# A change to a kernel

A Trainium2 kernel in raw Bass. Each change is traced through the code before it is run; then its result is given, and at the end why.

## The inputs

From the reference program:

~~~python
D_MODEL = 2048
BATCH = 1
SEQ = 256
DEPTH = 1
ATTN_HEADS = 16
ATTN_HEAD_DIM = 128
ATTN_W = ATTN_HEADS * ATTN_HEAD_DIM
SSM_HEADS = 32
SSM_HEAD_DIM = 64
SSM_W = SSM_HEADS * SSM_HEAD_DIM
MIX_W = ATTN_W + SSM_W
SSM_GROUPS = 8
SSM_HEADS_PER_GROUP = SSM_HEADS // SSM_GROUPS
SSM_STATE = 128
CONV_WIDTH = 5
CONV_DIM = SSM_W + 2 * SSM_GROUPS * SSM_STATE
CHUNK = 128
IN_W = 3 * ATTN_W + SSM_W + CONV_DIM + 2 * SSM_HEADS
DILATED_PATTERNS = ((128, 1), (512, 4), (2048, 16))
BLK = 64
NUM_BUCKETS = 32
MAX_DISTANCE = 1024
NEG_INF = -1e30
D_FF = 4 * D_MODEL
EPS = 1e-6
kernel_name = "hybrid_dilated_attn_ssd_block"
_drawn_inputs = setup_inputs
def setup_inputs(seed: int = 0) -> dict:
    key = jax.random.key(seed)
    ks = jax.random.split(key, 20)
    f32 = jnp.float32
    nrm = lambda k, shape, s: jax.random.normal(k, shape, f32) * s
    dt0 = jnp.exp(jax.random.uniform(ks[8], (DEPTH, 2, SSM_HEADS), f32,
                                     math.log(1e-3), math.log(1e-1)))
    return {
        "x": nrm(ks[0], (BATCH, SEQ, D_MODEL), 1.0),
        "norm_mix_g": 1.0 + nrm(ks[1], (DEPTH, D_MODEL), 0.02),
        "w_in": nrm(ks[2], (DEPTH, D_MODEL, IN_W), D_MODEL ** -0.5),
        "q_norm_g": 1.0 + nrm(ks[3], (DEPTH, ATTN_HEAD_DIM), 0.02),
        "k_norm_g": 1.0 + nrm(ks[4], (DEPTH, ATTN_HEAD_DIM), 0.02),
        "rel_bias": nrm(ks[5], (NUM_BUCKETS, ATTN_HEADS), 0.5),
        "conv_w": nrm(ks[6], (DEPTH, CONV_WIDTH, CONV_DIM), CONV_WIDTH ** -0.5),
        "conv_b": nrm(ks[7], (DEPTH, CONV_DIM), 0.01),
        "dt_bias": dt0 + jnp.log(-jnp.expm1(-dt0)),
        "a_log": jnp.log(jax.random.uniform(ks[9], (DEPTH, 2, SSM_HEADS), f32, 1.0, 16.0)),
        "d_skip": 1.0 + nrm(ks[10], (DEPTH, SSM_HEADS), 0.1),
        "ssd_norm_g": 1.0 + nrm(ks[11], (DEPTH, SSM_W), 0.02),
        "w_out": nrm(ks[12], (DEPTH, MIX_W, D_MODEL), MIX_W ** -0.5),
        "norm_mlp_g": 1.0 + nrm(ks[13], (DEPTH, D_MODEL), 0.02),
        "w_up": nrm(ks[14], (DEPTH, D_MODEL, D_FF), D_MODEL ** -0.5),
        "w_down": nrm(ks[15], (DEPTH, D_FF, D_MODEL), D_FF ** -0.5),
    }
def setup_inputs(seed=0):
    import zlib
    import numpy as np
    out = dict(_drawn_inputs(seed))
    spreads = {}
    factors = {'norm_mix_g': 2.921,
     'q_norm_g': 8.0,
     'k_norm_g': 8.0,
     'conv_b': 5.512,
     'ssd_norm_g': 4.533,
     'norm_mlp_g': 3.404}
    for name, (base, spread) in spreads.items():
        noise = np.random.default_rng([zlib.crc32(name.encode()), seed]).standard_normal(out[name].shape)
        drawn = base * np.exp(spread * noise) if base else spread * noise
        out[name] = __import__('jax').numpy.asarray(drawn.astype(out[name].dtype))
    for name, factor in factors.items():
        out[name] = (out[name] * factor).astype(out[name].dtype)
    return out
~~~

## The kernel

This version passes the check below. Parts that the changes do not touch are left out, as marked.

~~~python
import math
from contextlib import ExitStack
import numpy as np
import concourse.bass as bass
from concourse import mybir
P = 128
SEQ, D_MODEL, D_FF = 256, 2048, 8192
HEADS, HEAD_DIM = 16, 128
SSM_HEADS, SSM_DIM, GROUPS = 32, 64, 8
PER_GROUP = SSM_HEADS // GROUPS
CONV_DIM = 4096
TAPS = 5
IN_W = 12352
BUCKETS = 32
EPS = 1e-6
PATTERNS = ((128, 1), (512, 4), (2048, 16))
TT = SEQ // P
UNIT = 512
KT = 16
CH = 8
KC = KT // CH
RING = 4
DVE_CHUNKS = (3, 7)
POOL_CHUNKS = tuple(j for j in range(CH) if j not in DVE_CHUNKS)
WIN = 3 * CH
LEAD = 3
# ... lines 27 to 32 stand in the diff
    max_exact = nb // 2
    n = np.abs(rel)
    nf = np.maximum(n, 1).astype(np.float32)
    large = max_exact + (np.log(nf / np.float32(max_exact)) / np.float32(math.log(1024 / max_exact))
                         * np.float32(nb - max_exact)).astype(np.int32)
    return (rel > 0) * nb + np.where(n < max_exact, n, np.minimum(large, nb - 1))
def bias_constants():
    rel = np.arange(512) - (SEQ - 1)
    table = np.zeros((BUCKETS + 1, 512), np.float32)
    table[t5_bucket(rel), np.arange(512)] = 1.0
    count = sum(((np.abs(rel) <= window // 2) & (rel % step == 0)).astype(int) for window, step in PATTERNS)
    table[BUCKETS] = np.where(count > 0, np.log(np.maximum(count, 1)), -1e30)
    return table
def build(nc, x, norm_mix_g, w_in, q_norm_g, k_norm_g, rel_bias, conv_w, conv_b, dt_bias, a_log,
# ... lines 47 to 60 left out
    with ctx:
# ... lines 62 to 65 left out
        def place(name, shape, dt=f32, at=None):
            size = 4 * int(np.prod(shape[1:]))
            offset = top[0] if at is None else at
            if at is None:
                top[0] += (size + 31) // 32 * 32
                assert top[0] <= end, (name, top[0], end)
            return nc.alloc_sbuf_tensor_at(name, shape, dt, offset=offset)
# ... lines 73 to 105 left out
        def at_of(cursor, size):
            offset = cursor[0]
            cursor[0] += size
            return offset
        lo1 = [cat_base + 32768]
        dt_raw = place("dt_raw", [P, KT, 64], at=at_of(lo1, 4096))
        dt_hi = place("dt_hi", [P, KT, 64], f32r, at=at_of(lo1, 4096))
        dt_lo = place("dt_lo", [P, KT, 64], f32r, at=at_of(lo1, 4096))
        lo2 = [cat_base + 32768]
        gate_t = place("gate_t", [P, 2, SEQ], at=at_of(lo2, 2048))
        gate = place("gate", [P, 2, SEQ], at=at_of(lo2, 2048))
        gate_sq = place("gate_sq", [P, 2, SEQ], at=at_of(lo2, 2048))
        xtok = place("xtok", [P, TT, SEQ], at=at_of(lo2, 2048))
        mean_sq = place("mean_sq", [P, SEQ], at=at_of(lo2, 1024))
        log_ms = place("log_ms", [P, SEQ], at=at_of(lo2, 1024))
        rnorm = place("rnorm", [P, SEQ], at=at_of(lo2, 1024))
        newton = place("newton", [P, SEQ], at=at_of(lo2, 1024))
        gate_n = gate_t
# ... lines 124 to 131 stand in the diff
        lo3 = [cat_base]
        conv = place("conv", [P, 4, SEQ], at=at_of(lo3, 4096))
        conv_t = place("conv_t", [P, 4, SEQ], at=at_of(lo3, 4096))
        xbc = place("xbc", [P, 4, SEQ], at=at_of(lo3, 4096))
        lo4 = [cat_base + 32768 + 16384]
        dtv = {n: place("dt_" + n, [64, SEQ], at=at_of(lo4, 1024))
               for n in ("v", "e", "r", "z", "z2", "p", "soft", "a")}
        prefix = place("prefix", [64, TT, P + 1], at=at_of(lo4, 1088))
        dt_rows = place("dt_rows", [64, 5, P], at=at_of(lo4, 2560))
        dtcol = place("dtcol", [64, 8], at=at_of(lo4, 64))
        one_row = place("one_row", [64, P], at=at_of(lo4, 512))
        qk_n = [place(n, [P, TT, UNIT], at=cat_base + 32768 * i + 12288) for i, n in enumerate(("q_n", "k_n"))]
        att = [phase]
        sq_tmp = place("sq_tmp", [P, TT, UNIT], at=at_of(att, 4096))
        v_tok = place("v_tok", [P, TT, UNIT], at=at_of(att, 4096))
        qkT = place("qkT", [P, 4, 2, SEQ], at=at_of(att, 8192))
        bias_t = [place(f"bias_t{i}", [P, ROW], at=at_of(att, 4 * ROW)) for i in range(2)]
        prob = [place(f"prob{i}", [P, TT, SEQ], at=at_of(att, 2048)) for i in range(2)]
        probT = place("probT", [P, TT, SEQ], at=at_of(att, 2048))
        soft = place("soft", [P, 2, 4, TT], at=at_of(att, 64))
# ... lines 152 to 154 left out
        acc = place("acc", [P, 4, TT, UNIT], at=at_of(mlp, 16384))
        sq_junk = place("sq_junk", [P, UNIT], at=at_of(mlp, 2048))
        relu_t = place("relu_t", [P, 4, SEQ], at=at_of(mlp, 4096))
        relu_sq = place("relu_sq", [P, 4, SEQ], at=at_of(mlp, 4096))
        ssum = place("ssum", [P, TT, 4], at=at_of(mlp, 32))
        inv_ms = place("inv_ms", [P, 3, TT], at=at_of(mlp, 32))
# ... lines 161 to 167 left out
        def sem(name):
            return ctx.enter_context(nc.semaphore(name))
        raw_in = [sem(f"raw_in{j}") for j in range(CH)]
        hi_ready, lo_pool, lo_dve, chunk_used = sem("hi_ready"), sem("lo_pool"), sem("lo_dve"), sem("chunk_used")
        x_in_s = [sem(f"x_in{t}") for t in range(TT)]
        rows_in, relw_in, col_in, dtw_in, dskip_in = (sem(n) for n in (
            "rows_in", "relw_in", "col_in", "dtw_in", "dskip_in"))
        consts, pool_masks = sem("consts"), sem("pool_masks")
        x_sq, x_sq_dve, x_ms, x_rs, x_scaled, x_scaled_act = (sem(n) for n in (
            "x_sq", "x_sq_dve", "x_ms", "x_rs", "x_scaled", "x_scaled_act"))
        params_t, params_ready, rel_done, rel_copied, rel_stored = (sem(n) for n in (
            "params_t", "params_ready", "rel_done", "rel_copied", "rel_stored"))
        xt_done, xg_ready, xh_ready, xl_ready = (sem(n) for n in ("xt_done", "xg_ready", "xh_ready", "xl_ready"))
        dt_hi_ready, dt_lo_ready, dt_done, dt_act, dt_step, dt_tok, decay_stored = (sem(n) for n in (
            "dt_hi_ready", "dt_lo_ready", "dt_done", "dt_act", "dt_step", "dt_tok", "decay_stored"))
# ... lines 183 to 189 stand in the diff
            "x_transposed", "xtok_ready", "cb_done", "cb_masked"))
        gated, gate_squared, norm_summed, ln_ready, rn_ready, newton_step, normed, ssd_hi, ssd_lo = (sem(n) for n in (
            "gated", "gate_squared", "norm_summed", "ln_ready", "rn_ready", "newton_step", "normed", "ssd_hi", "ssd_lo"))
        z_tanh, z_ready = sem("z_tanh"), sem("z_ready")
        qk_sq, qk_ss, qk_ms, qk_rs, qk_normed, v_copied = (sem(n) for n in (
            "qk_sq", "qk_ss", "qk_ms", "qk_rs", "qk_normed", "v_copied"))
        bias_in = [sem(f"bias_in{i}") for i in range(2)]
        qk_transposed, qkT_ready, scores, logits, neg_max, probs, recip, p_normed = (sem(n) for n in (
            "qk_transposed", "qkT_ready", "scores", "logits", "neg_max", "probs", "recip", "p_normed"))
        p_transposed, pT_ready, pv_done, att_hi, att_lo = (sem(n) for n in (
            "p_transposed", "pT_ready", "pv_done", "att_hi", "att_lo"))
        xres_in, added, squared_mid, mid_step = sem("xres_in"), sem("added"), sem("squared_mid"), sem("mid_step")
        relu_done, relu_squared, hid_hi_s, hid_lo_s, down_added, out_stored = (sem(n) for n in (
# ... lines 203 to 215 left out
        def _(sp):
            def load(U, j, pieces):
                if positive(U):
                    wait_low(sp, U - 1, j)
                at = 0
                for src in pieces:
                    n = src.shape[-1]
                    sp.dma_start(raw[j][:, :, at:at + n], src).then_inc(raw_in[j], 16 * len_of[len(pieces)])
                    at += n
            len_of = {1: 3, 3: 1}
            def in_cols(j, c0, n=UNIT):
                return w_in_v[:, KC * j:KC * (j + 1), ds(c0, n)]
            def ssd_window(w, m):
                for s in range(WIN):
                    r, j = divmod(s, CH)
                    if r < 2:
                        g = 2 * w + r
                        load(3 * w + r, j, [in_cols(j, COL_X + 256 * g, 256), in_cols(j, COL_B + 128 * g, 128),
                                            in_cols(j, COL_C + 128 * g, 128)])
# ... lines 235 to 255 stand in the diff
                    sp.wait_ge(logits, 4 * g + h + 1)
                    sp.dma_start(bias_t[h % 2][:, :].rearrange("p (o j) -> p o j", o=1),
                                 rel_tiles[:, ds(4 * g + h, 1), :]).then_inc(bias_in[h % 2], 16)
            def att_window(a, m, g):
                for s in range(WIN):
                    r, j = divmod(s, CH)
                    load(12 + 3 * a + r, j, [in_cols(j, (COL_Q, COL_K, COL_V)[r] + UNIT * a)])
                    if m is not None:
                        decay_loads(s, None, m)
                    if g is not None:
                        load_bias(s, g)
            sp.dma_start(x_in[:, 0, :].rearrange("p (n c) -> p n c", c=UNIT), x_v[:, 0]).then_inc(x_in_s[0], 16)
            ssd_window(0, None)
            with sp.Fori(1, 4) as w:
                ssd_window(w, w - 1)
            sp.wait_ge(rel_stored, 32)
            att_window(0, 3, None)
            with sp.Fori(1, 4) as a:
                att_window(a, None, a - 1)
            for n in range(8):
                slab = 1 - n // 4
                for j in range(CH):
# ... lines 278 to 281 left out
                    if s == 12:
                        sp.wait_ge(chunk_used, CH * MIX_UNITS)
                        for t in range(TT):
                            sp.dma_start(xres[:, :, t, :], x_v[:, t]).then_inc(xres_in, 16)
# ... lines 286 to 293 left out
            with sp.Fori(1, 4) as q:
                mlp_quarter(q)
            for n in range(4):
                sp.wait_ge(down_added, 4 * 3 + n + 1)
                for t in range(TT):
                    sp.dma_start(out_v[:, t, n, :], acc[:, n, t, :]).then_inc(out_stored, 16)
            sp.wait_ge(out_stored, 16 * 4 * TT)
# ... lines 301 to 355 left out
        def _(act):
# ... lines 357 to 369 left out
            act.dma_start(dskip_all[:, :], d_skip[0:1, :].broadcast_to([P, SSM_HEADS])).then_inc(dskip_in, 16)
# ... lines 371 to 388 left out
            def xbc_copy(G, i):
                act.wait_ge(chunk_used, 24 * G_pair(G, i) + CH * (i + 1))
                if not isinstance(G, int) or G > 1:
                    act.wait_ge(conv_step, 20 * (G - 1))
                act.wait_ge(consts, 8)
                act.activation(conv_in[:, i, :, 2:2 + SEQ], tiles(i), ACT.Copy).then_inc(xbc_in, 1)
            def G_pair(G, i):
                return (G - i) // 2 if isinstance(G, int) else pair_of[0]
            pair_of = [None]
            def z_tanh_of(m):
                act.wait_ge(chunk_used, 24 * (m + 1))
                act.wait_ge(gated, 2 * m + 1)
# ... lines 401 to 427 stand in the diff
                        act.activation(rnorm[:, :], log_ms[:, :], ACT.Exp, scale=-0.5).then_inc(rn_ready, 1)
                        act.wait_ge(normed, G + 1)
                        for c in range(2):
                            ins = act.activation(cat_hi[:, ds(KT + 2 * G + c, 1), :], gate_n[:, c:c + 1, :], ACT.Copy,
                                                 scale=parB[:, ds(96 + 2 * G + c, 1)])
                        ins.then_inc(ssd_hi, 1)
            def qk_square(n, a):
                i = n_parity[0]
                act.wait_ge(chunk_used, 24 * (4 + a) + CH * (i + 1))
                if positive(n):
                    act.wait_ge(qk_ss, n)
                act.activation(sq_tmp[:, :, :], bank_pair(i), ACT.Square).then_inc(qk_sq, 1)
# ... lines 440 to 444 left out
            def att_slot(s, g):
                for h in range(4):
                    H = 4 * g + h
                    if s == 6 + 4 * h:
                        act.wait_ge(neg_max, H + 1)
                        for t in range(TT):
                            ins = act.activation(prob[h % 2][:, t, :], prob[h % 2][:, t, :], ACT.Exp,
                                                 bias=soft[:, h % 2, 1, t:t + 1], accum_out=soft[:, h % 2, 2, t:t + 1])
                        ins.then_inc(probs, 1)
                    if s == 8 + 4 * h:
                        act.wait_ge(p_transposed, H + 1)
                        act.activation(probT[:, :, :], M1.rearrange("p (t s) -> p t s", t=2), ACT.Copy)\
                            .then_inc(pT_ready, 1)
                    if s == 10 + 4 * h:
                        act.wait_ge(pv_done, H + 1)
                        act.activation(cat_hi[:, ds(H, 1), :], M1[:, 0:SEQ].rearrange("p (o s) -> p o s", o=1),
# ... lines 461 to 470 left out
            act.activation(dtcol[:, 2:3], dtcol[:, 1:2], ACT.Exp).then_inc(dt_act, 1)
            for s in range(CH - LEAD, WIN):
# ... lines 473 to 476 left out
                if s == 7:
                    act.wait_ge(dt_step, 2)
                    act.activation(dtv["e"][:, :], dtv["e"][:, :], ACT.Exp, scale=-1.0).then_inc(dt_act, 1)
                if s == 8:
                    act.wait_ge(rel_stored, 16)
                    act.dma_start(rel_tiles.rearrange("p h j -> h p j"),
                                  bass.AP(rel_rows.tensor, P - 1, [[512, HEADS], [-1, P], [1, ROW]]))\
                        .then_inc(rel_stored, 16)
                if s == 11:
                    act.wait_ge(dt_step, 20)
                    act.dma_start(decay_rows[0:32, :].rearrange("h (c s) -> h c s", c=TT),
                                  prefix[0:32, :, 1:P + 1]).then_inc(decay_stored, 16)
                    act.dma_start(decay_rows[32:64, :].rearrange("h (c s) -> h c s", c=TT),
                                  prefix[32:64, :, 0:P]).then_inc(decay_stored, 16)
                if s == 10:
# ... lines 492 to 497 stand in the diff
                    if s == 2:
                        z_tanh_of(m)
                    ssd_slot(s, m)
                    if s == 10:
                        pair_of[0] = w
                        xbc_copy(2 * w, 0)
                    if s == 18:
                        pair_of[0] = w
                        xbc_copy(2 * w + 1, 1)
            def att_window(a, m, g):
                for s in range(WIN):
                    high_ahead(12 + 3 * a, s)
# ... lines 510 to 516 stand in the diff
                        att_slot(s, g)
                    if s == 10:
                        n_parity[0] = 0
                        qk_square(2 * a, a)
                    if s == 18:
                        n_parity[0] = 1
                        qk_square(2 * a + 1, a)
            with act.Fori(1, 4) as w:
                ssd_window(w, w - 1)
            att_window(0, 3, None)
            with act.Fori(1, 4) as a:
                att_window(a, None, a - 1)
            for n in range(8):
# ... lines 530 to 572 left out
        def _(dve):
            tt_, ts_, stt_ = dve.tensor_tensor, dve.tensor_scalar, dve.scalar_tensor_tensor
            dve.sem_inc(gated, 1)
            dve.sem_inc(att_lo, 1)
            dve.sem_inc(logits, 2)
# ... lines 578 to 586 left out
            dve.tensor_copy(parA[:, :], M0[:, 0:P]).then_inc(params_ready, 1)
            dve.tensor_copy(parB[:, :], M0[:, P:P + 114]).then_inc(params_ready, 1)
            dve.wait_ge(params_ready, 2)
            ts_(parA[:, :], parA[:, :], 0.5, None, ALU.mult).then_inc(params_ready, 1)
            ts_(parB[:, 0:64], parB[:, 0:64], 0.5, None, ALU.mult).then_inc(params_ready, 1)
            ts_(parB[:, 96:112], parB[:, 96:112], 0.5, None, ALU.mult).then_inc(params_ready, 1)
            ts_(gqk[:, :], parB[:, 112:113], parB[:, 113:114], 1.0 / math.sqrt(HEAD_DIM), ALU.mult, ALU.mult)\
                .then_inc(params_ready, 1)
            dve.wait_ge(dskip_in, 16)
            for i in range(2):
                dve.tensor_copy(dskip[64 * i:64 * i + 64, :], dskip_all[64 * i:64 * i + 64, i:SSM_HEADS:2])\
                    .then_inc(params_ready, 1)
            def x_gain(R, g0):
# ... lines 600 to 605 left out
                gain = parB[:, g0 + KC * r:g0 + KC * r + KC].rearrange("p (t o) -> p t o", o=1)\
                    .broadcast_to([P, KC, SEQ])
                tt_(xg[R % 2][:, :, :], (M0, M1)[R % 2].rearrange("p (t s) -> p t s", t=KC), gain, ALU.mult)\
                    .then_inc(xg_ready, 1)
            def x_low(R):
                r = R % 8
                dve.wait_ge(xh_ready, R + 1)
                tt_(actT_lo[:, KC * r:KC * r + KC, :], xg[R % 2][:, :, :],
                    actT_hi[:, KC * r:KC * r + KC, :].bitcast(f32), ALU.subtract).then_inc(xl_ready, 1)
            def low(U, j):
                i = j % RING
                dve.wait_ge(hi_ready, CH * U + j + 1)
                tt_(w_lo[i][:, :, :], raw[j][:, :, :], w_hi[i][:, :, :].bitcast(f32), ALU.subtract).then_inc(lo_dve, 1)
            def low_ahead(U0, s):
# ... lines 620 to 628 stand in the diff
                        (0, 0, 0, f), (0, 1, 2, f), (0, 1, 1, f), (1, 0, 0, b), (1, 0, 2, b), (1, 1, 1, b))):
# ... lines 630 to 636 stand in the diff
                    ins = stt_(w[:, k0:k1, :], w[:, k0:k1, :], tokp[:, src, ds(col, 1)], cbm[:, k0:k1, :],
                               ALU.mult, ALU.mult)
                ins.then_inc(scaled, 1)
                dve.wait_ge(scaled, H + 1)
                tt_(w[:, 0:6:5, :], w[:, 0:3:2, :], w[:, 3:6:2, :], ALU.add).then_inc(mix_ready, 1)
            def convolve(G, i, taps):
                dve.wait_ge(xbc_in, G + 1)
                for k in taps:
                    for c in range(4):
                        tile = 2 * G + c if c < 2 else (16 + G if c == 2 else 24 + G)
                        wt = parA[:, ds(32 * k + tile, 1)] if k < 4 else parB[:, ds(tile, 1)]
                        src = conv_in[:, i, c, k:k + SEQ]
                        if k == 0:
                            ts_(conv[:, c, :], src, wt, parB[:, ds(32 + tile, 1)], ALU.mult, ALU.add)\
                                .then_inc(conv_step, 1)
                        else:
                            dve.wait_ge(conv_step, 20 * G + 4 * (k - 1) + c + 1)
                            stt_(conv[:, c, :], src, wt, conv[:, c, :], ALU.mult, ALU.add).then_inc(conv_step, 1)
            def silu(G):
                dve.wait_ge(conv_tanh, G + 1)
                stt_(xbc[:, :, :], conv_t[:, :, :], 1.0, conv[:, :, :], ALU.add, ALU.mult).then_inc(xbc_ready, 1)
            def mask_cb(G):
                dve.wait_ge(cb_done, G + 1)
                cb = M1.rearrange("p (t l) -> p t l", l=P)
                for k0, k1, b in ((0, 2, 0), (2, 3, 3), (3, 4, 0), (4, 6, 2)):
# ... lines 662 to 668 stand in the diff
                ins.then_inc(m0_free, 1)
                dve.wait_ge(m0_free, G + 2)
                dve.wait_ge(z_ready, pair_of[0] + 1)
                tt_(gate[:, :, :], gate_t[:, :, :], zs[:, 2 * i:2 * i + 2, :], ALU.mult).then_inc(gated, 1)
            pair_of = [None]
            def group_norm(G):
                dve.wait_ge(norm_summed, G + 1)
                ts_(mean_sq[:, :], M1[:, 0:SEQ], 1.0 / (4 * 256), EPS, ALU.mult, ALU.add).then_inc(m1_free, 1)
                dve.wait_ge(rn_ready, G + 1)
                stt_(newton[:, :], rnorm[:, :], -0.5, rnorm[:, :], ALU.mult, ALU.mult).then_inc(newton_step, 1)
                dve.wait_ge(newton_step, 3 * G + 1)
                dve.wait_ge(m1_free, G + 2)
                tt_(newton[:, :], newton[:, :], mean_sq[:, :], ALU.mult).then_inc(newton_step, 1)
                dve.wait_ge(newton_step, 3 * G + 2)
                stt_(rnorm[:, :], newton[:, :], 1.5, rnorm[:, :], ALU.add, ALU.mult).then_inc(newton_step, 1)
                dve.wait_ge(newton_step, 3 * G + 3)
                rb = rnorm[:, :].rearrange("p (o s) -> p o s", o=1).broadcast_to([P, 2, SEQ])
                tt_(gate_n[:, :, :], gate[:, :, :], rb, ALU.mult).then_inc(normed, 1)
                dve.wait_ge(normed, G + 1)
                dve.wait_ge(ssd_hi, G + 1)
                for c in range(2):
                    k = ds(KT + 2 * G + c, 1)
                    ins = stt_(cat_lo[:, k, :], gate_n[:, c:c + 1, :], parB[:, ds(96 + 2 * G + c, 1)],
                               cat_hi[:, k, :].bitcast(f32), ALU.mult, ALU.subtract)
                ins.then_inc(ssd_lo, 1)
# ... lines 694 to 727 stand in the diff
                dve.wait_ge(qk_sq, n + 1)
                sq = sq_tmp[:, :, :].rearrange("p t (h e) -> p (t h) e", e=HEAD_DIM)
                dve.tensor_reduce(qk_s[:, 0, :], sq, axis=AX.X, op=ALU.add).then_inc(qk_ss, 1)
                dve.wait_ge(qk_ss, n + 1)
                ts_(qk_s[:, 1, :], qk_s[:, 0, :], 1.0 / HEAD_DIM, EPS, ALU.mult, ALU.add).then_inc(qk_ms, 1)
            def qk_norm(n, i, a):
                dve.wait_ge(qk_rs, n + 1)
                if positive(4 * a):
                    dve.wait_ge(qk_transposed, 4 * a)
                rs = qk_s[:, 2, :].rearrange("p (h o) -> p h o", o=1).broadcast_to([P, 8, HEAD_DIM])
                tt_(qk_n[i][:, :, :].rearrange("p t (h e) -> p (t h) e", e=HEAD_DIM),
                    bank_pair(i).rearrange("p t (h e) -> p (t h) e", e=HEAD_DIM), rs, ALU.mult).then_inc(qk_normed, 1)
            def att_slot(s, g):
                for h in range(4):
                    H = 4 * g + h
                    i = h % 2
                    if s == h + 1:
                        dve.wait_ge(qk_transposed, H + 1)
                        ts_(qkT[:, h, 0, :], (M0, M1)[i][:, 0:SEQ], gqk[:, 0:1], None, ALU.mult)
                        dve.tensor_copy(qkT[:, h, 1, :], (M0, M1)[i][:, SEQ:2 * SEQ]).then_inc(qkT_ready, 1)
                    if s == 5 + 4 * h:
                        dve.wait_ge(scores, H + 1)
# ... lines 750 to 757 left out
                        dve.wait_ge(logits, H + 3)
                        ts_(soft[:, i, 1, :], soft[:, i, 0, :], -1.0, None, ALU.mult).then_inc(neg_max, 1)
                    if s == 6 + 4 * h:
                        dve.wait_ge(probs, H + 1)
                        dve.reciprocal(soft[:, i, 3, :], soft[:, i, 2, :]).then_inc(recip, 1)
                        dve.wait_ge(recip, H + 1)
# ... lines 764 to 766 left out
                    if s == 10 + 4 * h:
                        dve.wait_ge(att_hi, H + 1)
                        tt_(cat_lo[:, ds(H, 1), :], M1[:, 0:SEQ].rearrange("p (o s) -> p o s", o=1),
                            cat_hi[:, ds(H, 1), :].bitcast(f32), ALU.subtract).then_inc(att_lo, 1)
# ... lines 771 to 814 left out
                    ts_(dt_rows[B, c, :], prefix[B, c, 0:P], -1.0, None, ALU.mult)
                    dve.tensor_copy(dt_rows[:, 3 + c, :], soft_dt[:, P * c:P * (c + 1)])
                ts_(dt_rows[F, 2, :], prefix[F, 0, 1:P + 1], -1.0, prefix[F, 0, P:P + 1], ALU.mult, ALU.add)
                then_step(ts_(dt_rows[B, 2, :], prefix[B, 1, 0:P], -1.0, prefix[B, 0, P:P + 1], ALU.mult, ALU.subtract))
            def dt_tokens():
                dve.wait_ge(dt_tok, 1)
                dve.tensor_copy(tokp[:, :, :].rearrange("p a h -> p (a h)"), M1[:, 0:320]).then_inc(m1_free, 1)
            for s in range(CH - LEAD, WIN):
                low_ahead(0, s)
                if s == 6:
                    dt_softplus()
                if s == 8:
# ... lines 827 to 832 stand in the diff
            def ssd_window(w, m):
                for s in range(WIN):
                    low_ahead(3 * w, s)
                    ssd_slot(s, m)
            def att_window(a, m, g):
# ... lines 838 to 844 stand in the diff
                        if s == 10 + 8 * i:
                            qk_sum(2 * a + i)
                        if s == 12 + 8 * i:
                            qk_norm(2 * a + i, i, a)
            with dve.Fori(1, 4) as w:
                ssd_window(w, w - 1)
            att_window(0, 3, None)
            with dve.Fori(1, 4) as a:
                att_window(a, None, a - 1)
            def out_add(n):
                dve.wait_ge(chunk_used, CH * (OUT_U + n + 1))
                dve.wait_ge(xres_in, 32)
# ... lines 857 to 905 left out
                    if j in DVE_CHUNKS:
                        low(MLP_U + 8 * q + n, j)
                    if 1 <= n <= 4 and j == 2:
                        relu_square(n - 1, q)
                    if 1 <= n <= 4 and j == 3:
                        hid_low(n - 1, q)
                    if n >= 5 and j == 2:
                        down_add(MLP_U + 8 * q + n - 1, n - 5, q)
                down_add(MLP_U + 8 * q + 7, 3, q)
            mlp_quarter(0)
            with dve.Fori(1, 4) as q:
                mlp_quarter(q)
        @block.tensor
# ... lines 919 to 925 stand in the diff
                res = tiles(pair)
                for kk in range(KC):
                    k = KC * j + kk
                    for c in range(4):
                        cols = slice(P * c, P * c + P)
                        for n, (w, a) in enumerate(((w_hi, actT_lo), (w_lo, actT_hi), (w_hi, actT_hi))):
                            ins = mm(res[:, c, :], w[i][:, kk, cols], a[:, k, :],
                                     k == 0 and n == 0 and c % 2 == 0,
                                     k == KT - 1 and n == 2, skip_group_check=True)
                ins.then_inc(chunk_used, 1)
            def chunk_by_tokens(U, j, pair, hi, lo, k0):
                wait_low(pe, U, j)
                i = j % RING
# ... lines 939 to 946 left out
            def rows_round(R):
                r = R % 8
                bank = (M0, M1)[R % 2]
                if positive(R - 1):
                    pe.wait_ge(xg_ready, R - 1)
                for kk in range(KC):
                    for t in range(TT):
                        k = KC * r + kk
                        src = (x_in[:, t, P * k:P * k + P] if R < 8 else
                               acc[:, k // 4, t, P * (k % 4):P * (k % 4) + P])
                        ins = pe.transpose(bank[:, SEQ * kk + P * t:SEQ * kk + P * t + P], src, ident[:, :])
                ins.then_inc(xt_done, 1)
# ... lines 959 to 965 stand in the diff
                            for c in range(2):
                                ins = pe.transpose(M0[:, SEQ * t + P * c:SEQ * t + P * c + P],
                                                   xbc[:, c, P * t:P * t + P], ident[:, :])
                        ins.then_inc(x_transposed, 1)
                        pe.wait_ge(m1_free, G + 1)
# ... lines 971 to 987 stand in the diff
                            ins = mm(M1[:, 0:SEQ], ones[:, :], gate_sq[:, c, :], c == 0, c == 1)
                        ins.then_inc(norm_summed, 1)
            def att_slot(s, g):
                for h in range(4):
                    H = 4 * g + h
                    if s == h:
                        pe.wait_ge(qk_normed, 2 * g + 2)
                        if h == 0:
                            pe.wait_ge(m0_free, 9)
                            pe.wait_ge(logits, 4 * g + 2)
                        if h == 1:
                            pe.wait_ge(m1_free, 9)
                            pe.wait_ge(att_lo, 4 * g + 1)
                        if h > 1:
                            pe.wait_ge(qkT_ready, H - 1)
# ... lines 1003 to 1007 left out
                    if s == 4 + 4 * h:
                        pe.wait_ge(qkT_ready, 4 * g + max(h + 1, 3))
                        if h > 0:
                            pe.wait_ge(logits, H + 2)
# ... lines 1012 to 1015 left out
                    if s == 7 + 4 * h:
                        pe.wait_ge(p_normed, H + 1)
                        if h == 0:
                            pe.wait_ge(qkT_ready, 4 * g + 4)
                        else:
                            pe.wait_ge(att_lo, H + 1)
# ... lines 1022 to 1026 left out
                    if s == 9 + 4 * h:
                        pe.wait_ge(pT_ready, H + 1)
# ... lines 1029 to 1039 left out
            pe.wait_ge(params_ready, 2)
# ... lines 1041 to 1068 left out
            def ssd_window(w, m):
                for s in range(WIN):
# ... lines 1071 to 1077 left out
                    ssd_slot(s, m)
            def att_window(a, m, g):
                for s in range(WIN):
                    r, j = divmod(s, CH)
                    if j == 0:
                        if m is not None:
# ... lines 1084 to 1089 left out
                    if m is not None:
                        ssd_slot(s, m)
                    if g is not None:
# ... lines 1093 to 1167 left out
~~~

## The check

Each version is built for the chip and then run in the instruction-level simulator with its race detector on. The run must end, and the outputs must be finite and agree with the reference within bounds. A version can fail by a data race, a semaphore race, a deadlock, NaN or inf, wrong values, a read of memory that it has not written, or a refusal by the build. The simulator fills memory that was never written with NaN and refuses most reads of bytes that still belong to an earlier tile.

## Change 1, to the kernel above

~~~diff
--- before.py
+++ after.py
@@ -27,6 +27,7 @@
 COL_Q, COL_K, COL_V, COL_Z, COL_X = 0, 2048, 4096, 6144, 8192
 COL_B, COL_C, COL_DT = 10240, 11264, 12288
 GROUP_SLOT = (0, 12)
+CONV_SLOTS = {6: (0, 1), 7: (2, 3), 9: (4,)}
 ROW = 384
 def t5_bucket(rel):
     nb = BUCKETS // 2
@@ -124,8 +125,8 @@
         hi1 = [phase + 4096]
         mask = place("mask", [P, 6, P], at=at_of(hi1, 3072))
         cbm = place("cbm", [P, 6, P], at=at_of(hi1, 3072))
-        mix = [place(f"mix{i}", [P, 6, P], at=at_of(hi1, 3072)) for i in range(2)]
-        decay = [place(f"decay{i}", [P, 2, PER_GROUP, SEQ], at=at_of(hi1, 8192)) for i in range(2)]
+        mix = [place(f"mix{i}", [P, 6, P], at=at_of(hi1, 3072)) for i in range(PER_GROUP)]
+        decay = place("decay", [P, 2, PER_GROUP, SEQ], at=at_of(hi1, 8192))
         zs = place("zs", [P, 4, SEQ], at=at_of(hi1, 4096))
         conv_in = place("conv_in", [P, 2, 4, SEQ + 4], at=at_of(hi1, 8320))
         assert hi1[0] <= end, (hi1[0], end)
@@ -183,7 +184,7 @@
         m0_free, m1_free = sem("m0_free"), sem("m1_free")
         xbc_in, conv_step, conv_tanh, xbc_ready = (sem(n) for n in (
             "xbc_in", "conv_step", "conv_tanh", "xbc_ready"))
-        decay_in = [sem(f"decay_in{i}") for i in range(2)]
+        decay_in = sem("decay_in")
         args_ready, decays_ready, scaled, mix_ready, y_done = (sem(n) for n in (
             "args_ready", "decays_ready", "scaled", "mix_ready", "y_done"))
         x_transposed, xtok_ready, cb_done, cb_masked = (sem(n) for n in (
@@ -235,21 +236,20 @@
                     else:
                         load(3 * w + r, j, [in_cols(j, COL_Z + UNIT * w)])
                     decay_loads(s, w, m)
-            def load_decay(i, g):
+            def load_decay(g):
                 src = decay_rows.rearrange("(d h) s -> d h s", d=2)[:, ds(PER_GROUP * g, PER_GROUP), :]
                 for d in range(2):
-                    sp.dma_start(decay[i][:, d], src[d:d + 1].broadcast_to([P, PER_GROUP, SEQ]))\
-                        .then_inc(decay_in[i], 16)
+                    sp.dma_start(decay[:, d], src[d:d + 1].broadcast_to([P, PER_GROUP, SEQ])).then_inc(decay_in, 16)
             def decay_loads(s, w, m):
-                if s == 12 and m is not None:
-                    sp.wait_ge(args_ready, 8 * m + 1)
-                    load_decay(1, 2 * m + 1)
-                if s == 22 and w is not None:
+                if s == 13 and m is not None:
+                    sp.wait_ge(args_ready, 8 * m + 4)
+                    load_decay(2 * m + 1)
+                if s == 23 and w is not None:
                     if positive(w):
-                        sp.wait_ge(args_ready, 8 * w - 4)
+                        sp.wait_ge(args_ready, 8 * w)
                     else:
                         sp.wait_ge(decay_stored, 32)
-                    load_decay(0, 2 * w)
+                    load_decay(2 * w)
             def load_bias(s, g):
                 if s in (10, 14, 18, 22):
                     h = (s - 10) // 4
@@ -401,27 +401,26 @@
                 act.activation(zs[:, :, :], tiles(2), ACT.Tanh, scale=0.5).then_inc(z_tanh, 1)
             def head_exp(H, h):
                 act.wait_ge(args_ready, H + 1)
-                act.activation(mix[h % 2][:, :, :], mix[h % 2][:, :, :], ACT.Exp).then_inc(decays_ready, 1)
-            def ssd_slot(s, m):
+                act.activation(mix[h][:, :, :], mix[h][:, :, :], ACT.Exp).then_inc(decays_ready, 1)
+            def conv_tanh_of(G):
+                act.wait_ge(conv_step, 20 * (G + 1))
+                act.activation(conv_t[:, :, :], conv[:, :, :], ACT.Tanh).then_inc(conv_tanh, 1)
+            def ssd_slot(s, m, more=True):
                 for i, o in enumerate(GROUP_SLOT):
                     G, k = 2 * m + i, s - o
                     if k == 1:
-                        head_exp(4 * G, 0)
-                        head_exp(4 * G + 1, 1)
+                        for h in range(PER_GROUP):
+                            head_exp(4 * G + h, h)
                     if k == 3:
-                        act.wait_ge(conv_step, 20 * (G + 1))
-                        act.activation(conv_t[:, :, :], conv[:, :, :], ACT.Tanh).then_inc(conv_tanh, 1)
-                    if k == 6:
                         act.wait_ge(x_transposed, G + 1)
                         act.activation(xtok[:, :, :], M0.rearrange("p (t s) -> p t s", t=2), ACT.Copy)\
                             .then_inc(xtok_ready, 1)
-                    if k == 7:
-                        head_exp(4 * G + 2, 2)
-                        head_exp(4 * G + 3, 3)
-                    if k == 10:
+                    if k == 8:
                         act.wait_ge(gated, G + 2)
                         act.activation(gate_sq[:, :, :], gate[:, :, :], ACT.Square).then_inc(gate_squared, 1)
-                    if k == 11:
+                    if k == 10 and (i == 0 or more):
+                        conv_tanh_of(G + 1)
+                    if k == 10:
                         act.wait_ge(m1_free, G + 2)
                         act.activation(log_ms[:, :], mean_sq[:, :], ACT.Ln).then_inc(ln_ready, 1)
                         act.wait_ge(ln_ready, G + 1)
@@ -492,6 +491,8 @@
                     xbc_copy(0, 0)
                 if s == 18:
                     xbc_copy(1, 1)
+                if s == GROUP_SLOT[1] + 10:
+                    conv_tanh_of(0)
             def ssd_window(w, m):
                 for s in range(WIN):
                     high_ahead(3 * w, s)
@@ -510,7 +511,7 @@
                     if m is not None:
                         if s == 2:
                             z_tanh_of(m)
-                        ssd_slot(s, m)
+                        ssd_slot(s, m, False)
                     if g is not None:
                         if s == 2:
                             v_copy(g)
@@ -620,9 +621,9 @@
                 n, j = divmod(s + LEAD, CH)
                 if j in DVE_CHUNKS:
                     low(U0 + n, j)
-            def decay_args(m, G, i, h):
-                H, w, rows = 4 * G + h, mix[h % 2], decay[i]
-                dve.wait_ge(decay_in[i], 32 * (m + 1))
+            def decay_args(G, h):
+                H, w, rows = 4 * G + h, mix[h], decay
+                dve.wait_ge(decay_in, 32 * (G + 1))
                 dve.wait_ge(y_done, H + 1)
                 f, b = ds(H, 1), ds(32 + H, 1)
                 for k, (d, l, src, col) in enumerate((
@@ -630,7 +631,7 @@
                     ins = ts_(w[:, k, :], rows[:, d, h, P * l:P * l + P], tokp[:, src, col], 0.0, ALU.add, ALU.min)
                 ins.then_inc(args_ready, 1)
             def mix_head(G, h):
-                H, w = 4 * G + h, mix[h % 2]
+                H, w = 4 * G + h, mix[h]
                 dve.wait_ge(decays_ready, H + 1)
                 dve.wait_ge(cb_masked, G + 1)
                 for k0, k1, src, col in ((0, 2, 3, H), (2, 3, 4, H), (3, 4, 3, 32 + H), (4, 6, 4, 32 + H)):
@@ -662,7 +663,7 @@
                     ins = tt_(cbm[:, k0:k1, :], cb[:, b:b + k1 - k0, :], mask[:, k0:k1, :], ALU.mult)
                 ins.then_inc(cb_masked, 1)
             def gate_group(G, i):
-                dve.wait_ge(y_done, 4 * G + 6)
+                dve.wait_ge(y_done, 4 * G + 8)
                 for c in range(2):
                     ins = stt_(gate_t[:, c, :], xbc[:, c, :], dskip[:, ds(2 * G + c, 1)],
                                M0[:, SEQ * c:SEQ * (c + 1)], ALU.mult, ALU.add)
@@ -694,34 +695,27 @@
             def z_silu(m):
                 dve.wait_ge(z_tanh, m + 1)
                 stt_(zs[:, :, :], zs[:, :, :], 1.0, tiles(2), ALU.add, ALU.mult).then_inc(z_ready, 1)
-            def ssd_slot(s, m):
+            def ssd_slot(s, m, more=True):
                 pair_of[0] = m
                 for i, o in enumerate(GROUP_SLOT):
                     G, k = 2 * m + i, s - o
-                    if k == 11:
-                        group_norm(G)
                     if k == 0:
-                        decay_args(m, G, i, 0)
-                        decay_args(m, G, i, 1)
-                        convolve(G, i, (0,))
-                    if k == 1:
-                        convolve(G, i, (1, 2))
-                    if k == 2:
-                        convolve(G, i, (3, 4))
+                        silu(G)
+                        for h in range(PER_GROUP):
+                            decay_args(G, h)
                     if k == 3:
-                        silu(G)
-                    if k == 6:
                         mask_cb(G)
                         mix_head(G, 0)
                         mix_head(G, 1)
-                    if k == 7:
-                        decay_args(m, G, i, 2)
-                        decay_args(m, G, i, 3)
-                    if k == 8:
+                    if k == 4:
                         mix_head(G, 2)
                         mix_head(G, 3)
+                    if k in CONV_SLOTS and (i == 0 or more):
+                        convolve(G + 1, 1 - i, CONV_SLOTS[k])
+                    if k == 8:
+                        gate_group(G, i)
                     if k == 10:
-                        gate_group(G, i)
+                        group_norm(G)
                 if s == 2:
                     z_silu(m)
             def qk_sum(n):
@@ -827,6 +821,10 @@
                     dt_sums()
                 if s == 13:
                     dt_tokens()
+                if s - GROUP_SLOT[1] in CONV_SLOTS:
+                    if s - GROUP_SLOT[1] == 6:
+                        dve.wait_ge(params_ready, 8)
+                    convolve(0, 0, CONV_SLOTS[s - GROUP_SLOT[1]])
             dve.wait_ge(pool_masks, 5)
             dve.wait_ge(m1_free, 1)
             dve.wait_ge(params_ready, 8)
@@ -838,7 +836,7 @@
                 for s in range(WIN):
                     low_ahead(12 + 3 * a, s)
                     if m is not None:
-                        ssd_slot(s, m)
+                        ssd_slot(s, m, False)
                     if g is not None:
                         att_slot(s, g)
                     for i in range(2):
@@ -919,7 +917,7 @@
         def _(pe):
             def mm(o, lhsT, rhs, first, last, **kw):
                 return pe.matmul(o, lhsT, rhs, start=first, stop=last, **kw)
-            pe.sem_inc(y_done, 2)
+            pe.sem_inc(y_done, PER_GROUP)
             def chunk_by_weights(U, j, pair, skip=False):
                 wait_low(pe, U, j)
                 i = j % RING
@@ -959,7 +957,7 @@
             def ssd_slot(s, m):
                 for i, o in enumerate(GROUP_SLOT):
                     G, k = 2 * m + i, s - o
-                    if k == 5:
+                    if k == 2:
                         pe.wait_ge(xbc_ready, G + 1)
                         pe.wait_ge(m0_free, G + 1)
                         for t in range(TT):
@@ -971,17 +969,17 @@
                         for t in range(TT):
                             ins = mm(M1[:, SEQ * t:SEQ * (t + 1)], xbc[:, 2, P * t:P * t + P], xbc[:, 3, :], True, True)
                         ins.then_inc(cb_done, 1)
-                    if k in (7, 9):
+                    if k in (5, 7):
                         pe.wait_ge(xtok_ready, G + 1)
-                        pe.wait_ge(mix_ready, 4 * G + k - 5)
+                        pe.wait_ge(mix_ready, 4 * G + k - 3)
                         for t in range(TT):
-                            for h in (k - 7, k - 6):
+                            for h in (k - 5, k - 4):
                                 ins = mm(M0[64 * (h % 2):64 * (h % 2) + 64, SEQ * (h // 2):SEQ * (h // 2 + 1)],
-                                         xtok[:, t, 64 * h:64 * h + 64], mix[h % 2][:, 4 * t:4 * t + 2, :],
+                                         xtok[:, t, 64 * h:64 * h + 64], mix[h][:, 4 * t:4 * t + 2, :],
                                          t == 0, t == TT - 1)
                                 if t == TT - 1:
                                     ins.then_inc(y_done, 1)
-                    if k == 11:
+                    if k == 10:
                         pe.wait_ge(gate_squared, G + 1)
                         pe.wait_ge(cb_masked, G + 1)
                         for c in range(2):
~~~

### Trace

1. The hunks in order.
 - `CONV_SLOTS` is added.
 - `mix` goes from 2 to 4 buffers and `decay` from 2 to 1.
 - `decay_in` becomes one semaphore.
 - SP loads move to s=13 and s=23 with new `args_ready` values.
 - ACT: `head_exp` runs four heads at k=1, `xtok` at k=3, `gate_sq` at k=8, and `conv_tanh_of(G+1)` plus the norm at k=10. The prologue gets `conv_tanh_of(0)` at s=22.
 - DVE: `silu` and four `decay_args` at k=0, mask and mixes at k=3/4, `convolve(G+1)` at k=6/7/9, gate at k=8, norm at k=10. The prologue convolves group 0 at s=18/19/21.
 - PE: `y_done` seed 4, transposes and cb at k=2, y at k=5/7, norm at k=10.

2. Layout, relative to `phase`.
 - Mask is 4096-7168, cbm 7168-10240, mix0 10240, mix1 13312, mix2 16384-19456, mix3 19456-22528.
 - Decay is 22528-30720, zs 30720-34816, conv_in 34816-43136.
 - The old total for mix plus decay was 6144+16384=22528. The new one is 12288+8192=20480, so the region shrinks by 2048 and the assert holds.
 - No partition or dtype changes.

3. Does the attention phase overwrite a live mix?
 - `bias_t0/1` lie at 16384-19456, exactly mix2. SP's `wait_ge(logits, 4*g+h+1)` is met by the seed of 2 for the first two loads, so it gives no protection.
 - The first bias load comes at s=10 of window a=1, after `load(16, 2)`, whose `wait_low(sp, 15, 2)` needs chunk 122 of the ring.
 - With RING 4 that slot's former chunk is 118 (unit 14, j=6), consumed by PE at s=22 of window 0. The last mix2 read is PE k=7, s=19, issued before it, and the Trainium skill's TensorE page says matmuls complete in program order.
 - The ring wait itself is left out, but reuse of `w_lo[i]` needs it. Closed.
 - DVE writes of `qkT` (mix0, mix1) and `prob` (mix3, decay) follow its own `wait_ge(y_done, 4*G+8)`=36. ACT's `v_tok` over mask and cbm follows `wait_ge(gated, 9)`, incremented after all mixes. Closed.

4. `y_done` seed 4.
 - `decay_args` for H waits H+1. Heads 0-3 need 1..4, all seeded.
 - H=4 needs 5, which is head 0 done, the previous reader of mix[0]. H=31 needs 32, which is head 27 done. Exact.
 - `gate_group(0)` needs 8 = 4+4. For G=7 it needs 36, the final total.
 - PE increments at t=1, h in order. Closed.

5. `decay_in`.
 - Each group adds 32 and DVE waits 32*(G+1).
 - Could two groups' DMAs share the semaphore in flight? SP waits `args_ready` 8m+4 before group 2m+1, and 8w before group 2w. Every head of the former group has then read, after its full 32 had arrived. Only one group is ever in flight.
 - Trips: w=0, s=23 loads G=0 after `decay_stored` 32. w=1, s=13 waits 4 and loads G=1; s=23 waits 8 and loads G=2. w=3, s=23 waits 24 and loads G=6. Attention window 0, s=13 waits 28 and loads G=7.
 - No cycle. SP's s=13 load needs lows for position 5 only, and DVE's args at s=0 and s=12 lie before the next needed load. Closed.

6. Convolution.
 - i=0 convolves 2m+1 from conv_in[1], copied at s=18 of the previous window. i=1 convolves 2m+2 from conv_in[0], copied at s=10 of the same window, before s=18.
 - Overwrite: `xbc_copy(2w,0)` waits 20(2w-1), so group 2w-2 is finished. `xbc_copy(2w+1,1)` waits 40w, so group 2w-1, convolved by s=9, is finished.
 - Slots hold taps (0,1), (2,3), (4,): 20 increments, and the internal wait 20G+4(k-1)+c+1 matches.
 - The last window passes False, so group 8 is neither convolved nor passed to tanh, while i=0 still serves group 7.

7. Prologue convolution.
 - `params_ready` totals 2+4+2=8, all earlier on DVE. `xbc_in` 1 comes from ACT s=10 and `conv_tanh_of(0)` waits 20.
 - DVE now reads the padding columns of conv_in before `wait_ge(pool_masks, 5)`. Are they initialised and ordered? Their writer is left out. ACT's copy waits `consts` 8 before touching conv_in, and `xbc_in` carries that order to DVE. The printed lines leave no gap shown.
 - `conv` and `conv_t` at cat_base+0..8192 are now written in the prologue. cat_hi SSM rows start at 16384, and the dt buffers sit past cat_base+32768. No printed buffer overlaps.

8. conv, conv_t and xbc reuse.
 - `silu(G)` at k=0 waits `conv_tanh` G+1. `convolve(G+1)` at k=6 overwrites conv after both tanh (already waited) and silu: DVE's k=3 wait on `cb_done` follows PE's wait on `xbc_ready`.
 - Tanh(G+1) overwrites conv_t after `conv_step` 20(G+2), which follows silu(G).
 - xbc is rewritten at the next k=0, after PE's reads (`cb_done` waited) and after gate at k=8. The same chain makes silu's result visible to `gate_group`.

9. PSUM.
 - M0: transposes wait `m0_free` G+1 (gate of G-1, k=8). y matmuls wait `xtok_ready`. Gate waits for all four heads.
 - Heads 2,3 start after heads 0,1 have closed their groups, so clearing the bank's bits harms nothing, and disjoint columns keep the data.
 - M1: cb waits `m1_free` G+1. The norm waits `cb_masked` G+1 and `gate_squared`. No two engines meet in a bank.
 - xtok is rewritten by ACT after x_transposed(G), later on PE than the y reads of G-1.

10. Deadlock by slot.
 - DVE 0 → ACT 1 and PE 2 → ACT 3 and DVE 3. DVE 3 → PE 5, DVE 4 → PE 7 → DVE 8 → ACT 8 → PE 10 → DVE 10 → ACT 10 (Ln/Exp) → DVE 10 again.
 - ACT's tanh(G+1) at k=10 needs DVE k=9 only.
 - PE never needs a later slot of ACT or DVE, so the LEAD 3 ring advances. Counts are right: `mix_ready` 4G+k-3 gives 4G+2 and 4G+4.
 - At s=22, tanh for the next group precedes its silu at s=0 of the next window.
 - zs: `z_silu` at s=2 precedes gate at s=8, and `z_tanh_of` waits for both earlier gates (`gated` 2m+1).

11. Weighing. No fault follows from the printed lines. The riskiest new accesses are the prologue's `convolve(0, 0, ...)`, closed by `wait_ge(xbc_in, G+1)` and `wait_ge(params_ready, 8)`, and mix2 beneath `bias_t`, closed by the ring behind `wait_low`. The remaining doubt is the left-out placements and initialisations that could touch the moved zs/conv_in or early conv. The forecast is a pass.

Verdict before the run: it passes the check (chance of passing: 82 in 100).

### Result

The version passed the check.

## Why change 1 passed

A near version deadlocked:

~~~text
DeadlockException: Deadlock detected!
simulate(): machine quiescent with 8 timeline(s) still parked — deadlock:
  Core 0: ACT waits for DVE, DVE waits for ACT.
  The program has branches, so an instruction said to be still to come may never run.
  Core 0: ACT is stuck at I-2257 (Activation, kernel.py:404): args_ready (Sem150) is 8 and must be >= 9. DVE I-3985 (TensorScalarPtr, kernel.py:631) adds 1 on each pass of its loop, and DVE is stuck in that loop at I-3943; 15 more instructions would add to it.
[cut]
~~~

From that version to this one:

~~~diff
--- before.py
+++ after.py
@@ -499,5 +499,5 @@
                     if s == 2:
                         z_tanh_of(m)
-                    ssd_slot(s, m, False)
+                    ssd_slot(s, m)
                     if s == 10:
                         pair_of[0] = w
~~~

Convolution and tanh now run one group ahead, so `silu(G)` at k=0 depends on a tanh issued during group G-1's slots. The easiest thing to break was the hand-over between windows. The group 2m+2 tanh is issued only by `if k == 10 and (i == 0 or more): conv_tanh_of(G + 1)` with i=1. ACT's `ssd_window` must therefore keep the default `more=True`, and only `att_window` may pass `False`, since group 8 does not exist.

The near version passed `False` in ACT's `ssd_window`. `conv_tanh` then received group 0 from the prologue and group 1 from i=0 of m=0, so it stopped at 2. `silu(2)` needs `dve.wait_ge(conv_tanh, G + 1)`, which is 3. DVE likely parked there, before `decay_args(2, 0)`.

`args_ready` stood at 8, the heads of groups 0 and 1. ACT's `act.wait_ge(args_ready, H + 1)` for H=8 needs 9, exactly as the message says. The printed part of the message names this ACT wait but not the semaphore on which DVE is stuck. The deciding rule comes from the code: each group's silu needs one tanh. In the passing version the tanh for group 2m+2 is issued at s=22, behind `act.wait_ge(conv_step, 20 * (G + 1))`, which DVE meets by k=9.

On a chip. No chip run of this version is shown, and a pass in the simulator leaves that open.

The trace in hindsight. Steps 6 and 10 decide it. Step 6 ties `False` to the last window, "while i=0 still serves group 7", and step 10 puts the s=22 tanh before the next window's silu. The recount agrees: the prologue gives 1 tanh, three ssd windows give 6 and the last window gives 1, which makes 8 for groups 0 to 7. The trace did not name ACT's call in `ssd_window` as the line that the hand-over rests on; its riskiest accesses were elsewhere. Step 3's ring argument and step 7's padding columns and cat placement rest on left-out lines. The pass settles both for the check.

To carry over. When a stage is moved one group ahead under a flag that suppresses the last trip, count for each engine the groups produced across the prologue, each window kind and the final window, and check that every engine suppresses only the group that does not exist.
